# A change to a kernel

A Trainium2 kernel in Tile for eight cores. Each change is traced through the code before it is run; then its result is given, and at the end why.

## The inputs

From the reference program:

~~~python
D_MODEL = 1024
BATCH = 1
SEQ = 512
DEPTH = 2
GRID_W = 64
CTX_LEN = 256
MIX_WIDTH = D_MODEL
RET_WIDTH = MIX_WIDTH // 2
RET_HEADS = 8
RET_HEAD_DIM = RET_WIDTH // RET_HEADS
FOURIER_WIDTH = MIX_WIDTH // 4
FOURIER_GROUPS = 4
CONV_WIDTH = MIX_WIDTH // 4
CONV_GROUPS = 4
CHUNK = 128
ROPE_BASE = 10000.0
FFN_HIDDEN = ((8 * D_MODEL // 3 + 127) // 128) * 128
EPS = 1e-6
Q0 = 0
K0 = Q0 + RET_WIDTH
V0 = K0 + RET_WIDTH
G0 = V0 + RET_WIDTH
F0 = G0 + RET_WIDTH
CB0 = F0 + FOURIER_WIDTH
CC0 = CB0 + CONV_WIDTH
CH0 = CC0 + CONV_WIDTH
IN_WIDTH = CH0 + CONV_WIDTH
kernel_name = 'hybrid_retention_fourier_shortconv_dit'
_drawn_inputs = setup_float32
def setup_float32(seed: int = 0) -> dict:
    key = jax.random.key(0)
    ks = jax.random.split(key, 14)
    f32 = jnp.float32
    def nrm(k, shape, scale):
        return jax.random.normal(k, shape, f32) * scale
    base = np.log(2.0 ** (5.0 + np.arange(RET_HEADS)) - 1.0).astype(np.float32)
    return {
        'x': nrm(ks[0], (BATCH, SEQ, D_MODEL), 1.0),
        'c': nrm(ks[1], (BATCH, D_MODEL), 1.0),
        'ctx': nrm(ks[2], (BATCH, CTX_LEN, D_MODEL), 1.0),
        'c_ctx': nrm(ks[3], (D_MODEL,), 1.0),
        'w_mod': nrm(ks[4], (DEPTH, D_MODEL, 6 * D_MODEL), D_MODEL ** -0.5),
        'b_mod': nrm(ks[5], (DEPTH, 6 * D_MODEL), 0.02),
        'w_in': nrm(ks[6], (DEPTH, D_MODEL, IN_WIDTH), D_MODEL ** -0.5),
        'ret_decay_logit': jnp.asarray(base) + nrm(ks[7], (DEPTH, 2, RET_HEADS), 0.1),
        'mix_conv_w': nrm(ks[8], (DEPTH, 3, CONV_WIDTH), 3 ** -0.5),
        'w_out': nrm(ks[9], (DEPTH, MIX_WIDTH, D_MODEL), MIX_WIDTH ** -0.5),
        'ffn_w_up': nrm(ks[10], (DEPTH, D_MODEL, 2 * FFN_HIDDEN), D_MODEL ** -0.5),
        'ffn_conv_w': nrm(ks[11], (DEPTH, 3, 2 * FFN_HIDDEN), 3 ** -0.5),
        'ffn_w_down': nrm(ks[12], (DEPTH, FFN_HIDDEN, D_MODEL), FFN_HIDDEN ** -0.5),
        'final_norm_g': 1.0 + nrm(ks[13], (D_MODEL,), 0.05),
    }
def setup_float32(seed=0):
    import zlib
    import numpy as np
    out = dict(_drawn_inputs(seed))
    spreads = {}
    factors = {}
    for name, (base, spread) in spreads.items():
        noise = np.random.default_rng([zlib.crc32(name.encode()), seed]).standard_normal(out[name].shape)
        drawn = base * np.exp(spread * noise) if base else spread * noise
        out[name] = __import__('jax').numpy.asarray(drawn.astype(out[name].dtype))
    for name, factor in factors.items():
        out[name] = (out[name] * factor).astype(out[name].dtype)
    return out
def setup_inputs():
    return {k: jnp.asarray(v).astype(jnp.bfloat16) for k, v in setup_float32(0).items()}
~~~

## The kernel

This version passes the check below. Parts that the changes do not touch are left out, as marked.

~~~python
import numpy as np
import ml_dtypes
import concourse.bass as bass
from concourse import mybir
F32 = mybir.dt.float32
BF = mybir.dt.bfloat16
ALU = mybir.AluOpType
ACTF = mybir.ActivationFunctionType
AXES = ("core_a", "core_b", "hbm")
GROUPS = [list(range(8))]
EPS = 1e-6
HP = 352
PS = (128, 128, 96)
def input_shard_spec():
    return {
        "c": (None, AXES),
        "c_ctx": (AXES,),
        "w_mod": (None, AXES, None),
        "ret_decay_logit": (None, None, AXES),
        "mix_conv_w": (None, None, AXES),
        "ffn_w_down": (None, AXES, None),
    }
def _bf(a):
    return np.ascontiguousarray(a.astype(ml_dtypes.bfloat16))
def _tables():
    tau = np.arange(256)[:, None].astype(np.float64)
    s = np.arange(256)[None, :].astype(np.float64)
    ae = 2 * np.pi * tau * (2 * s) / 512
    ao = 2 * np.pi * tau * (2 * s + 1) / 512
    dft = np.stack([np.cos(ae), -np.sin(ae), np.cos(ao), -np.sin(ao)], axis=1)
    dft = dft.reshape(2, 128, 4, 256).transpose(1, 0, 2, 3)
    c = np.arange(64)[:, None].astype(np.float64)
    ch = np.zeros((8, 64, 64))
    for r in range(8):
        cp = (r % 2) * 32 + np.arange(32)[None, :]
        ch[r, :, :32] = np.cos(2 * np.pi * c * cp / 64) / 8
        ch[r, :, 32:] = np.sin(2 * np.pi * c * cp / 64) / 8
    t = np.arange(512)
    freq = 10000.0 ** (-np.arange(16) / 16.0)
    ang = np.concatenate([(t // 64)[:, None] * freq, (t % 64)[:, None] * freq], axis=1).T
    cos = np.tile(np.cos(ang), (4, 1))
    sin = np.concatenate([-np.sin(ang), np.sin(ang)] * 2, axis=0)
    rope = np.stack([cos, sin], axis=1)
    perm = np.zeros((128, 128))
    for m in range(128):
        b, d = divmod(m, 64)
        perm[b * 64 + (d + 32) % 64, m] = 1.0
    misc = np.concatenate([np.eye(128), perm], axis=1)
    return _bf(dft), _bf(ch), _bf(rope), _bf(misc)
def kernel(tc, ins, outs):
    nc = tc.nc
    out = outs[0]
    dft_np, ch_np, rope_np, misc_np = _tables()
    dft_d = nc.inline_tensor(dft_np, name="dft_tab")
    ch_d = nc.inline_tensor(ch_np, name="ch_tab")
    rope_d = nc.inline_tensor(rope_np, name="rope_tab")
    misc_d = nc.inline_tensor(misc_np, name="misc_tab")
    pid = nc.sync.partition_id()
    import contextlib
    from concourse.mybir import EngineType as ET
    with contextlib.ExitStack() as es:
        es.enter_context(tc.manual_schedule(engines={ET.PE, ET.DVE, ET.Activation, ET.SP}))
        W = es.enter_context(tc.sbuf_pool(name="w", bufs=1))
        X = es.enter_context(tc.sbuf_pool(name="xch", bufs=1))
        T = es.enter_context(tc.sbuf_pool(name="tmp", bufs=2))
        PM = es.enter_context(tc.psum_pool(name="pm", bufs=4))
        PA = es.enter_context(tc.psum_pool(name="pa", bufs=2))
        PT = es.enter_context(tc.psum_pool(name="pt", bufs=1))
        PJ = es.enter_context(tc.psum_pool(name="pj", bufs=1))
        dma = nc.sync.dma_start
        V = nc.vector
        misc = W.tile([128, 256], BF, name="misc")
        cc_raw = W.tile([128, 2], BF, name="cc_raw")
        xnat = W.tile([128, 1024], BF, name="xnat")
        wmc = {}
        def load_wm(l, c):
            t = X.tile([128, 2048], BF, name=f"wm{l}{c}", tag="wm", bufs=3)
            if l:
                V.memset(t[0:1, 0:1], 0.0)
            dma(out=t[:], in_=ins["w_mod"][l, :, c * 2048:(c + 1) * 2048])
            wmc[l, c] = t
        brow = W.tile([96, 128], BF, name="brow")
        dl = W.tile([128, 4], BF, name="dl")
        cwrow = W.tile([6, 2, HP], BF, name="cwrow")
        grow = W.tile([8, 128], BF, name="grow")
        mcw = W.tile([128, 6], BF, name="mcw")
        rope = W.tile([128, 2, 512], BF, name="rope")
        dft = W.tile([128, 2, 4, 256], BF, name="dft")
        chd = W.tile([64, 64], BF, name="chd")
        wi = [W.tile([128, 8, 224], BF, name=f"wi{l}") for l in range(2)]
        wv = [W.tile([128, 8, 192], BF, name=f"wv{l}") for l in range(2)]
        wf = [W.tile([128, 8, 64], BF, name=f"wf{l}") for l in range(2)]
        wo = [W.tile([128, 1024], BF, name=f"wo{l}") for l in range(2)]
        wu = [W.tile([128, 8, 2, HP], BF, name=f"wu{l}") for l in range(2)]
        wd = [W.tile([128, 3, 1024], BF, name=f"wd{l}") for l in range(2)]
        def load_wi(l, part):
            src = ins["w_in"][l].rearrange("(k p) n -> p k n", p=128)
            if part == 0:
                for (w_, o, n, base) in ((wi, 0, 64, 0), (wi, 64, 64, 512)):
                    dma(out=w_[l][:, :, o:o + n], in_=src[:, :, bass.ds(pid * 64 + base, n)])
                for (o, base) in ((192, 2304), (128, 2560), (160, 2816)):
                    dma(out=wi[l][:, :, o:o + 32], in_=src[:, :, bass.ds(pid * 32 + base, 32)])
                return
            if part == 1:
                dma(out=wf[l][:], in_=src[:, :, bass.ds((pid // 2) * 64 + 2048, 64)])
                return
            for (w_, o, n, base) in ((wv, 0, 64, 1024), (wv, 128, 64, 1536)):
                dma(out=w_[l][:, :, o:o + n], in_=src[:, :, bass.ds(pid * 64 + base, n)])
        def load_wo(l):
            dma(out=wo[l][0:64, :], in_=ins["w_out"][l, bass.ds(pid * 64, 64), :])
            dma(out=wo[l][96:128, :], in_=ins["w_out"][l, bass.ds(pid * 32 + 512, 32), :])
            dma(out=wo[l][64:96, :], in_=ins["w_out"][l, bass.ds(pid * 32 + 768, 32), :])
        def load_up(l, k):
            src = ins["ffn_w_up"][l].rearrange("(k p) n -> p k n", p=128)
            dma(out=wu[l][:, k:k + 4, 0, :], in_=src[:, k:k + 4, bass.ds(pid * HP, HP)])
            dma(out=wu[l][:, k:k + 4, 1, :], in_=src[:, k:k + 4, bass.ds(pid * HP + 2816, HP)])
        def load_down(l):
            for k in range(3):
                dma(out=wd[l][:PS[k], k, :], in_=ins["ffn_w_down"][l, 128 * k:128 * k + PS[k], :])
        nc.scalar.dma_start(out=cc_raw[:, 0:1], in_=ins["c"].rearrange("o p -> p o"))
        nc.scalar.dma_start(out=cc_raw[:, 1:2], in_=ins["c_ctx"].rearrange("(p o) -> p o", o=1))
        nc.scalar.dma_start(out=dl[:], in_=ins["ret_decay_logit"].rearrange("l d o -> o (l d)").broadcast_to([128, 4]))
        dma(out=xnat[0:32, :], in_=ins["ctx"][0, bass.ds(pid * 32, 32), :])
        dma(out=xnat[32:64, :], in_=ins["x"][0, bass.ds(pid * 32, 32), :])
        dma(out=xnat[64:96, :], in_=ins["x"][0, bass.ds(pid * 32 + 256, 32), :])
        load_wm(0, 0)
        dma(out=misc[:], in_=misc_d[:, :])
        dma(out=brow[:], in_=ins["b_mod"].rearrange("l (t c) -> (l t) c", c=128))
        dma(out=chd[:], in_=ch_d[bass.ds(pid, 1), :, :].rearrange("o a b -> (o a) b"))
        load_wi(0, 0)
        ident = misc[:, 0:128]
        perm = misc[:, 128:256]
        def ag(dst, src, pat, stream):
            with tc.collective(replica_groups=GROUPS, shared_outs=[dst], sems=1, stream=stream) as cc:
                (r,) = cc.sems
                inc = cc.remote_dma_broadcast_einops(dst, src, remote_sem=r, repeat=pat)
                cc.wait_inc(r, inc, acquire=[dst])
        def ag2(dst, src, stream):
            with tc.collective(replica_groups=GROUPS, shared_outs=[dst[:]], sems=1, stream=stream) as cc:
                (r,) = cc.sems
                inc = cc.remote_dma_broadcast_einops(dst[:], src, remote_sem=r, repeat="R (p f) c -> S (R p) f c",
                                                     sizes={"f": 2})
                cc.wait_inc(r, inc, acquire=[dst[:]])
        def a2a(dst, src, stream):
            with tc.collective(replica_groups=GROUPS, shared_outs=[dst], sems=1, stream=stream) as cc:
                (r,) = cc.sems
                inc = cc.remote_dma_broadcast_einops(dst, src, remote_sem=r, rearrange="R p S f -> S p R f")
                cc.wait_inc(r, inc, acquire=[dst])
        BN = "CAB"
        I32 = mybir.dt.int32
        C0, C1, C2 = 0.63541677, -0.04858394, 0.00166861
        SV = float(np.sqrt(C2 * 2.0 ** -64))
        QA = C1 * 2.0 ** -64 / SV
        QB = C0 * 2.0 ** -64
        pend = []
        def tick():
            if pend:
                pend.pop(0)()
        def drain():
            while pend:
                tick()
        def neg_rsqrt(src, n, rows=128):
            xe = T.tile([rows, n], F32, name="rq_x", tag=f"rq_x{n}")
            t = T.tile([rows, n], F32, name="rq_t", tag=f"rq_t{n}")
            w = T.tile([rows, n], F32, name="rq_w", tag=f"rq_w{n}")
            r = T.tile([rows, n], F32, name="rq_r", tag=f"rq_r{n}", bufs=3)
            V.tensor_scalar(out=xe[:], in0=src, scalar1=EPS, scalar2=None, op0=ALU.add)
            tick()
            V.tensor_scalar(out=t[:].bitcast(I32), in0=xe[:].bitcast(I32), scalar1=1, scalar2=-1,
                            op0=ALU.logical_shift_right, op1=ALU.bitwise_xor)
            tick()
            V.scalar_tensor_tensor(out=w[:], in0=t[:], scalar=2.0 ** -64, in1=t[:], op0=ALU.mult, op1=ALU.mult)
            tick()
            V.scalar_tensor_tensor(out=w[:], in0=w[:], scalar=SV * 2.0 ** -64, in1=xe[:], op0=ALU.mult, op1=ALU.mult)
            tick()
            V.scalar_tensor_tensor(out=w[:], in0=w[:], scalar=QA, in1=w[:], op0=ALU.add, op1=ALU.mult)
            tick()
            V.scalar_tensor_tensor(out=r[:], in0=w[:], scalar=QB, in1=t[:], op0=ALU.add, op1=ALU.mult)
            tick()
            return r
        epsb = W.tile([128, 1], F32, name="epsb")
        V.memset(epsb[:], EPS)
        def root_a(src, n, rows=128):
            r = T.tile([rows, n], F32, name="rt", tag=f"rt{n}", bufs=3)
            nc.scalar.activation(r[:], src, ACTF.Sqrt, bias=epsb[:rows])
            return r
        def root(src, n, rows=128):
            r = root_a(src, n, rows)
            V.reciprocal(r[:], r[:])
            return r
        def preload(f):
            nc.scalar.activation(dmy[:], lnb[:] if f == ACTF.Silu else epsb[:], f)
        ones = W.tile([128, 128], BF, name="ones")
        V.memset(ones[:], 1.0 / 1024)
        nid = W.tile([128, 128], F32, name="nid")
        lnb = W.tile([128, 1], F32, name="lnb")
        V.memset(lnb[:], float(np.log(0.125)))
        warm_ = W.tile([128, 512], BF, name="warm")
        V.memset(warm_[:], 0.0)
        dmy = W.tile([128, 1], F32, name="dmy")
        nc.scalar.activation(dmy[:], lnb[:], ACTF.Silu)
        cs = W.tile([128, 2], BF, name="cs")
        nc.scalar.activation(cs[:], cc_raw[:], ACTF.Silu)
        pj = PJ.tile([128, 512], F32, name="pj")
        def warm(n):
            for _ in range(n):
                nc.tensor.matmul(pj[:], lhsT=warm_[:, 0:128], rhs=warm_[:], start=True, stop=True)
        nb = W.tile([128, 96], F32, name="nb")
        mod = [W.tile([128, 48, 2], F32, name=f"mod{l}") for l in range(2)]
        mrc = {}
        def mods_send(l, t0, t1, stream):
            mods_go(l, t0, t1, stream, mods_mm(l, t0, t1))
        def mods_mm(l, t0, t1):
            n = t1 - t0
            if l:
                pm_ = PM.tile([128, n, 2], F32, name="pmod", tag="mm")
            else:
                pm_ = PT.tile([128, n, 2], F32, name="pmod", tag="pt")
            for j in range(n):
                nc.tensor.matmul(pm_[:, j, :], lhsT=wmc[l, (t0 + j) // 16][:, ((t0 + j) % 16) * 128:((t0 + j) % 16 + 1) * 128],
                                 rhs=cs[:], start=True, stop=True)
            return pm_
        def mods_go(l, t0, t1, stream, pm_):
            n = t1 - t0
            snd = X.tile([128, n * 2], F32, name=f"ms{l}_{t0}")
            rcv = X.tile([128, 8, n * 2], F32, name=f"mr{n}", tag="mr")
            V.tensor_copy(snd[:], pm_[:].rearrange("p a b -> p (a b)"))
            ag(rcv[:], snd[:], "R p f -> S p R f", stream)
            mrc[l, t0] = rcv
        def mods_recv(l, t0, t1):
            n = t1 - t0
            m = mod[l][:, t0:t1, :]
            V.tensor_reduce(out=m.rearrange("p a b -> p (a b)"), in_=mrc[l, t0][:].rearrange("p r f -> p f r"),
                            axis=mybir.AxisListType.X, op=ALU.add)
            V.tensor_tensor(out=m, in0=nb[:, l * 48 + t0:l * 48 + t1].unsqueeze(2).to_broadcast([128, n, 2]), in1=m,
                            op=ALU.subtract)
        NU = 896
        dif = X.tile([128, NU], F32, name="dif")
        nc.gpsimd.iota(dif[:], pattern=[[1, NU]], base=-384, channel_multiplier=-1,
                       allow_small_or_imprecise_dtypes=True)
        Gm = [W.tile([128, NU], BF, name=f"G{l}") for l in range(2)]
        Gc = [W.tile([128, 640], BF, name=f"Gc{l}") for l in range(2)]
        def mask_a(l):
            a = X.tile([128, NU], F32, name="ma", bufs=2)
            nc.scalar.activation(a[:], dif[:], ACTF.Copy, scale=ld[:, 2 * l:2 * l + 1])
            return a
        def mask_e(l):
            lf, nlb = ld[:, 2 * l:2 * l + 1], nl[:, 2 * l + 1:2 * l + 2]
            e1 = X.tile([128, 640], BF, name="e1")
            e2 = X.tile([128, 640], BF, name="e2")
            nc.scalar.activation(e1[:], dif[:, 0:640], ACTF.Exp, bias=eb_[:, 2 * l:2 * l + 1], scale=lf)
            nc.scalar.activation(e2[:], dif[:, 0:640], ACTF.Exp, bias=eb_[:, 2 * l + 1:2 * l + 2], scale=nlb)
            nc.gpsimd.tensor_tensor(out=Gc[l][:], in0=e1[:], in1=e2[:], op=ALU.add)
        def mask_min(l, a):
            V.scalar_tensor_tensor(out=a[:], in0=dif[:], scalar=nl[:, 2 * l + 1:2 * l + 2], in1=a[:],
                                   op0=ALU.mult, op1=ALU.min)
        def mask_fin(l, a):
            nc.scalar.activation(Gm[l][:], a[:], ACTF.Exp, bias=lnb[:])
            V.scalar_tensor_tensor(out=Gm[l][:, 384:512], in0=ident, scalar=0.125, in1=Gm[l][:, 384:512],
                                   op0=ALU.mult, op1=ALU.add)
        z = W.tile([128, 4], F32, name="dz")
        za = W.tile([128, 4], F32, name="dza")
        ld = W.tile([128, 4], F32, name="ld")
        V.tensor_scalar(out=z[:], in0=dl[:], scalar1=0.0, scalar2=None, op0=ALU.min)
        V.scalar_tensor_tensor(out=za[:], in0=z[:], scalar=2.0, in1=dl[:], op0=ALU.mult, op1=ALU.subtract)
        nl = W.tile([128, 4], F32, name="nl")
        eb_ = W.tile([128, 4], F32, name="eb_")
        def decay_scalars():
            V.tensor_tensor(out=ld[:], in0=z[:], in1=za[:], op=ALU.subtract)
            V.tensor_scalar(out=nl[:], in0=ld[:], scalar1=-1.0, scalar2=None, op0=ALU.mult)
            for l in range(2):
                V.tensor_scalar(out=eb_[:, 2 * l:2 * l + 1], in0=ld[:, 2 * l:2 * l + 1], scalar1=512.0,
                                scalar2=lnb[:], op0=ALU.mult, op1=ALU.add)
                V.tensor_scalar(out=eb_[:, 2 * l + 1:2 * l + 2], in0=ld[:, 2 * l + 1:2 * l + 2], scalar1=256.0,
                                scalar2=lnb[:], op0=ALU.mult, op1=ALU.add)
        sqn = T.tile([96, 1024], BF, name="sqn", tag="xh", bufs=2)
        msn = T.tile([96, 1], F32, name="msn", bufs=1)
        preload(ACTF.Exp)
        nc.scalar.activation(sqn[:], xnat[0:96, :], ACTF.Square, scale=1.0 / 32, accum_out=msn[:])
        nc.scalar.activation(za[:], za[:], ACTF.Exp)
        nc.scalar.activation(za[:], za[:], ACTF.Ln, bias=1.0)
        preload(ACTF.Exp)
        rn = neg_rsqrt(msn[:], 1, 96)
        xh = T.tile([96, 1024], BF, name="xh", tag="xh", bufs=2)
        V.tensor_scalar(out=xh[:], in0=xnat[0:96, :], scalar1=rn[:], scalar2=None, op0=ALU.mult)
        mods_send(0, 0, 16, "M")
        decay_scalars()
        def bt(ap):
            return ap.unsqueeze(2).to_broadcast([128, 8, 32])
        def bk(ap):
            return ap.unsqueeze(1).to_broadcast([128, 8, 32])
        ptx = PM.tile([128, 8, 96], BF, name="ptx", tag="mm")
        for k in range(8):
            nc.tensor.transpose(ptx[:, k, :], xh[:, k * 128:(k + 1) * 128], ident[0:96, 0:96])
        xg = [None] * 3
        def send_x(b):
            hs = X.tile([128, 8, 32], BF, name=f"hs{b}")
            if b == 1:
                nc.scalar.copy(hs[:], ptx[:, :, 32 * b:32 * b + 32])
            else:
                V.tensor_copy(hs[:], ptx[:, :, 32 * b:32 * b + 32])
            hb = X.tile([128, 8, 8, 32], BF, name=f"h{b}")
            ag(hb[:], hs[:], "R p a b -> S p R a b", BN[b])
            xg[b] = hb
        send_x(0)
        V.memset(wf[0][0:1, 0, 0:1], 0.0)
        load_wi(0, 1)
        load_wi(0, 2)
        dma(out=mcw[0:32, :], in_=ins["mix_conv_w"].rearrange("l t c -> c (l t)"))
        send_x(1)
        xall = W.tile([128, 3, 8, 32], F32, name="xall")
        xr = [xall[:, b] for b in range(3)]
        xrp = {}
        def load_xr_pe():
            p = PM.tile([128, 8, 96], BF, name="ptr", tag="mm")
            for k in range(8):
                nc.tensor.transpose(p[:, k, :], xnat[0:96, k * 128:(k + 1) * 128], ident[0:96, 0:96])
            xrp[0] = p
        def load_xr_out():
            V.tensor_copy(xall[:].rearrange("p b k t -> p k b t"), xrp[0][:].rearrange("p k (b t) -> p k b t", b=3))
        pb = PT.tile([128, 96], BF, name="pb", tag="pt")
# ... lines 322 to 331 left out
        def prep_wi_t(l):
            p1 = (PA if l else PM).tile([64, 8, 128], BF, name="pwf", tag="pa" if l else "mm")
            for k in range(8):
                nc.tensor.transpose(p1[:, k, :], wf[l][:, k, :], ident)
            return p1
        def prep_wi_a(l):
            prep_wi_c(l, prep_wi_t(l))
        def prep_wi_c(l, p1):
            wfT = T.tile([64, 8, 128], BF, name="wfT", tag="xh", bufs=2)
            V.tensor_copy(wfT[:], p1[:])
            wfT_[l] = wfT
        def prep_wi_b(l):
            p2 = PM.tile([128, 8, 64], F32, name="mm", tag="mm")
            for k in range(8):
                nc.tensor.matmul(p2[:, k, :], lhsT=wfT_[l][:, k, :], rhs=chd[:], start=True, stop=True)
            nc.scalar.copy(wv[l][:, :, 64:128], p2[:])
        hbuf = {}
        psh = W.tile([128, 8, 2], F32, name="psh")
        def modulate(b, na=0, np_=0):
            s = 0 if b > 0 else 1
            hm = X.tile([128, 8, 256], BF, name=f"hm{b}", tag=f"rc{b}")
            for k in range(8):
# ... lines 354 to 357 left out
                else:
                    eng = nc.gpsimd if k >= 8 - na - np_ else V
                    eng.tensor_scalar(out=o_, in0=xg[b][:, :, k, :], scalar1=sc_, scalar2=mod[0][:, k, s:s + 1],
                                      op0=ALU.mult, op1=ALU.subtract)
            hbuf[b] = hm[:].rearrange("p k t -> p k t")
        def gate(ap, after=None):
            if after is None:
                V.memset(ap, 0.0)
            else:
                V.tensor_copy(ap, after)
        def loads0():
            gate(rope[0:1, 0, 0:1])
            dma(out=rope[:], in_=rope_d[:, :, :])
            load_wm(0, 1)
            load_wm(0, 2)
            cwsrc = ins["ffn_conv_w"].rearrange("l t c -> (l t) c")
            dma(out=cwrow[:, 0, :], in_=cwsrc[:, bass.ds(pid * HP, HP)])
            dma(out=cwrow[:, 1, :], in_=cwsrc[:, bass.ds(pid * HP + 2816, HP)])
            dma(out=dft[:], in_=dft_d[:, :, :, :])
            load_wo(0)
        def loads0_ffn():
            gate(wu[0][0:1, 0, 0, 0:1])
            load_up(0, 0)
            load_up(0, 4)
            for h in range(3):
                load_wm(1, h)
            load_wi(1, 1)
        mcwf = W.tile([128, 6], F32, name="mcwf")
        dg = W.tile([128, 6, 32], BF, name="dg")
        def prep_dg():
            nc.gpsimd.tensor_copy(mcwf[0:32, :], mcw[0:32, :])
            for j in range(6):
                nc.gpsimd.tensor_scalar(out=dg[0:32, j, :], in0=ident[0:32, 0:32], scalar1=mcwf[0:32, j:j + 1],
                                        scalar2=None, op0=ALU.mult)
        rbuf, upre = {}, {}
        racc = {}
        def red_pre(b):
            ps = PA.tile([128, 8, 32], F32, name="psum_r", tag="pa")
            nc.tensor.matmul(ps[:].rearrange("p a b -> p (a b)"), lhsT=nid[:], rhs=xr[b].rearrange("p a b -> p (a b)"),
                             start=True, stop=False)
            racc[b] = ps
        def red_sum(b):
            pre = b in racc
            ps = racc.pop(b) if pre else PA.tile([128, 8, 32], F32, name="psum_r", tag="pa")
            for r in range(8):
                nc.tensor.matmul(ps[:].rearrange("p a b -> p (a b)"), lhsT=ident, rhs=rbuf[b][:, r, :],
                                 start=(r == 0 and not pre), stop=(r == 7))
            return ps, pre
        def red(b, mod_sc):
            red_fin(b, mod_sc, red_sum(b))
        def red_fin(b, mod_sc, acc):
            s = 0 if b > 0 else 1
            ps, pre = acc
            sq = T.tile([128, 8, 32], BF, name="sq", bufs=3)
            u = T.tile([128, 8, 32], F32, name="upre", bufs=3)
            if pre:
                nc.scalar.activation(sq[:], ps[:], ACTF.Square)
                V.tensor_tensor(out=u[:], in0=ps[:], in1=bt(mod_sc(s)), op=ALU.mult)
                upre[b] = (sq, u, ps)
                return
            V.tensor_tensor(out=xr[b], in0=xr[b], in1=ps[:], op=ALU.subtract)
            nc.scalar.activation(sq[:], xr[b], ACTF.Square)
            nc.gpsimd.tensor_tensor(out=u[:], in0=xr[b], in1=bt(mod_sc(s)), op=ALU.mult)
            upre[b] = (sq, u, None)
        def sc_of(l, which):
            o = 24 * which + 8
            return lambda s: mod[l][:, o:o + 8, s]
        def nrm(b, l, which, fill=None):
            s = 0 if b > 0 else 1
            sq, u, acc = upre[b]
            ps = PT.tile([128, 32], F32, name="pn", tag="pt")
# ... lines 429 to 436 left out
            hs = X.tile([128, 32, 8] if which == 0 else [128, 8, 32], BF, name=f"hs{b}")
            h1 = T.tile([128, 8, 32], F32, name="h1")
# ... lines 439 to 445 left out
            if which == 0:
                hb = X.tile([128, 8, 32, 8], BF, name=f"h{b}")
                hbuf[b] = hb[:].rearrange("p r t k -> p k (r t)")
            else:
                hb = X.tile([128, 8, 8, 32], BF, name=f"h{b}")
                hbuf[b] = hb[:].rearrange("p r k t -> p k r t")
            ag(hb[:], hs[:], "R p a b -> S p R a b", BN[b])
        def proj_evac(b, l, goff, snd, ps, d, on_dve):
            s = 0 if b > 0 else 1
            if on_dve:
                V.tensor_tensor(out=snd[:, :, d:d + 2, :].rearrange("p s d t -> p d s t"),
                                in0=ps[:].rearrange("p d (s t) -> p d s t", s=8),
                                in1=mod[l][:, goff + d:goff + d + 2, s].unsqueeze(2).unsqueeze(3)
                                .to_broadcast([128, 2, 8, 32]), op=ALU.mult)
            else:
                for i in range(2):
                    nc.scalar.activation(snd[:, :, d + i, :], ps[:, i, :].rearrange("p (s t) -> p s t", s=8),
                                         ACTF.Copy, scale=mod[l][:, goff + d + i, s:s + 1])
        def proj_end(b, snd):
            rc = X.tile([128, 8, 256], BF, name=f"rc{b}")
            a2a(rc[:], snd[:].rearrange("p s d t -> p s (d t)"), BN[b])
            rbuf[b] = rc
        def proj_send(b, l, goff, lhs_fn, rhs_fn, nk, mid=None):
            snd = X.tile([128, 8, 8, 32], BF, name=f"sd{b}")
            pss = []
            for k in range(nk):
                for d in range(0, 8, 2):
                    if k == 0:
                        pss.append(PM.tile([128, 2, 256], F32, name="mm", tag="mm"))
# ... lines 475 to 483 left out
        NB = (256, 512)
        qT = [W.tile([64, n], BF, name=f"qT{i}") for i, n in enumerate(NB)]
        kT = W.tile([64, 768], BF, name="kT")
        vf = W.tile([128, 6, 192], BF, name="vf")
        sg = W.tile([128, 6, 64], BF, name="sg")
        ccb = W.tile([96, 768], BF, name="ccb")
        zp = [W.tile([32, n + 2], BF, name=f"zp{i}") for i, n in enumerate(NB)]
        for i, n in enumerate(NB):
            nc.gpsimd.memset(zp[i][:, 0:1], 0.0)
            nc.gpsimd.memset(zp[i][:, n + 1:n + 2], 0.0)
        y = [W.tile([128, n], BF, name=f"y{i}") for i, n in enumerate(NB)]
        def hk(b, k):
            return hbuf[b][:, k]
        qk_ = {}
        def inproj_q(b, l, kv_only=False):
            ps = PM.tile([128, 256], F32, name="mm", tag="mm")
            for k in range(8):
                nc.tensor.matmul(ps[:], lhsT=wi[l][:, k, 0:128], rhs=hk(b, k), start=(k == 0), stop=(k == 7))
            if b == 0:
                if not kv_only:
                    nc.scalar.copy(qT[0][:, :], ps[0:64, :])
                nc.scalar.copy(kT[:, 0:256], ps[64:128, :])
                return None
            qk = T.tile([128, 256], BF, name="qk")
            nc.scalar.copy(qk[:], ps[:])
            return qk
        def inproj_a(b, l, kv_only=False, mid=None, post=None):
            c0 = 256 * b
# ... lines 512 to 515 left out
            if not kv_only:
                pc = PM.tile([96, 256], F32, name="mm", tag="mm")
# ... lines 518 to 521 left out
            if b > 0:
                pr = PA.tile([128, 256], F32, name="prope", tag="pa")
                nc.tensor.matmul(pr[:], lhsT=perm, rhs=qk[:], start=True, stop=True)
                ra = T.tile([128, 256], BF, name="ra")
                rb = T.tile([128, 256], BF, name="rb")
# ... lines 527 to 536 left out
        def inproj_b(b, l, kv_only=False, mid=None):
            nv = 64 if kv_only else 192
            pv = PM.tile([128, 2, 192], F32, name="mm", tag="mm")
            for j in range(2):
                if j and mid:
                    mid()
                for k in range(8):
                    nc.tensor.matmul(pv[:, j, 0:nv], lhsT=hbuf[b][:, k, 128 * j:128 * j + 128], rhs=wv[l][:, k, 0:nv],
                                     start=(k == 0), stop=(k == 7))
            V.tensor_copy(vf[:, 2 * b:2 * b + 2, 0:nv], pv[:, :, 0:nv])
        def inproj(b, l, kv_only=False):
            inproj_a(b, l, kv_only)
            inproj_b(b, l, kv_only)
        def gates(i):
            t0, nt = ((0, 2), (2, 4))[i]
            nc.scalar.activation(sg[:, t0:t0 + nt, :], vf[:, t0:t0 + nt, 128:192], ACTF.Silu)
        sts = {}
        def score(i, l, j, how="dve"):
            n = NB[i]
            ps = PM.tile([128, n], F32, name="mm", tag="mm")
# ... lines 557 to 562 left out
            st = T.tile([128, n], BF, name="st", tag=f"st{i}", bufs=6 if i else 2)
            if how == "dve":
                V.tensor_tensor(out=st[:], in0=ps[:], in1=g, op=ALU.mult)
            else:
                sr = T.tile([128, n], BF, name="sr", bufs=3)
                nc.scalar.copy(sr[:], ps[:])
                (nc.gpsimd if how == "pool" else V).tensor_tensor(out=st[:], in0=sr[:], in1=g, op=ALU.mult)
            sts[i, j] = st
        po_, pg_, rr_ = {}, {}, {}
        def ov(i, tiles, first, last, halves=(0, 2)):
            for t0 in halves[:NB[i] // 256]:
                if first:
                    po_[i, t0] = PA.tile([128, 2, 64], F32, name="po", tag="pa")
                po = po_[i, t0]
                for jj, j in enumerate(tiles):
                    for t in range(2):
                        nc.tensor.matmul(po[:, t, :], lhsT=sts[i, j][:, 128 * (t0 + t):128 * (t0 + t) + 128],
                                         rhs=vf[:, j, 0:64], start=(first and jj == 0 and t == 0),
                                         stop=(last and jj == len(tiles) - 1 and t == 1))
        def head_sq(i, t0):
            osq = T.tile([128, 2, 64], F32, name="osq")
            nc.scalar.activation(osq[:], po_[i, t0][:], ACTF.Square, scale=0.125)
            ms = T.tile([128, 2], F32, name="ms", bufs=3)
            V.tensor_reduce(out=ms[:], in_=osq[:], axis=mybir.AxisListType.X, op=ALU.add)
            return ms
        def head_mul(i, t0, rr):
            g0 = t0 if i == 0 else t0 + 2
            pg = T.tile([128, 2, 64], BF, name="pg")
            V.tensor_tensor(out=pg[:], in0=po_[i, t0][:], in1=sg[:, g0:g0 + 2, :], op=ALU.mult)
            V.reciprocal(rr[:], rr[:])
            yn = T.tile([128, 2, 64], BF, name="yn", bufs=3)
            for t in range(2):
                V.tensor_scalar(out=yn[:, t, :], in0=pg[:, t, :], scalar1=rr[:, t:t + 1], scalar2=None, op0=ALU.mult)
            rr_[i, t0] = yn
        def head_norm(i, t0=0):
            ms = head_sq(i, t0)
            head_mul(i, t0, root_a(ms[:], 2))
        def head_out(i, t0=0):
            py = PM.tile([64, 2, 128], BF, name="mm", tag="mm")
            for t in range(2):
                nc.tensor.transpose(py[:, t, :], rr_[i, t0][:, t, :], ident)
            nc.scalar.mul(y[i][0:64, 128 * t0:128 * t0 + 256], py[:].rearrange("p a b -> p (a b)"), 1.0)
        def mconv(i, l):
            n = NB[i]
            c0 = 0 if i == 0 else 256
            pc = PM.tile([128, n], F32, name="mm", tag="mm")
            for t in range(3):
                nc.tensor.matmul(pc[64:96, :], lhsT=dg[0:32, 3 * l + t, :], rhs=zp[i][:, t:t + n],
                                 start=(t == 0), stop=(t == 2), tile_position=(0, 64))
            return pc
        def mconv_out(i, pc):
            n = NB[i]
            c0 = 0 if i == 0 else 256
            V.tensor_tensor(out=y[i][64:96, :], in0=pc[64:96, :], in1=ccb[64:96, c0:c0 + n], op=ALU.mult)
        fs_ = {}
        def four_prep():
            fs = T.tile([128, 2, 2, 64], BF, name="fs", bufs=1)
            V.tensor_tensor(out=fs[:, 0], in0=vf[:, 2:4, 64:128], in1=vf[:, 4:6, 64:128], op=ALU.add)
            V.tensor_tensor(out=fs[:, 1], in0=vf[:, 2:4, 64:128], in1=vf[:, 4:6, 64:128], op=ALU.subtract)
            fs_[0] = fs
        def four(i):
            if i == 0:
                pf = PT.tile([128, 256], F32, name="pf", tag="pt")
# ... lines 626 to 630 left out
            else:
                fs = fs_[0]
                pf = PT.tile([128, 2, 256], F32, name="pf", tag="pt")
# ... lines 634 to 640 left out
        def four_out():
            nc.scalar.mul(y[1][96:128, :].rearrange("p (s e) -> p e s", e=2), fs_[1][96:128, :, :], 512.0 ** -0.5)
        wsnd = {}
        def wout(b, l, ds=(0, 2, 4, 6), engs=(0, 1, 0, 1)):
            i, z0 = (0, 0) if b == 0 else (1, 256 * (b - 1))
            if ds[0] == 0:
                wsnd[b] = X.tile([128, 8, 8, 32], BF, name=f"sd{b}")
            for d, e in zip(ds, engs):
                ps = PM.tile([128, 2, 256], F32, name="mm", tag="mm")
                for j in range(2):
                    nc.tensor.matmul(ps[:, j, :], lhsT=wo[l][:, (d + j) * 128:(d + j) * 128 + 128],
                                     rhs=y[i][:, z0:z0 + 256], start=True, stop=True)
                proj_evac(b, l, 16, wsnd[b], ps, d, e)
            if ds[-1] == 6:
                proj_end(b, wsnd[b])
# ... lines 656 to 680 left out
        cw = W.tile([128, 3, 2, 6], F32, name="cw")
        dcv = W.tile([128, 2, 3, 3, 128], BF, name="dcv")
        def prep_dcv(l):
            for p in range(1 if l else 0, 3):
                for t in range(3):
                    V.tensor_scalar(out=dcv[:PS[p], l, p, t, 0:PS[p]], in0=ident[:PS[p], :PS[p]],
                                    scalar1=cw[:PS[p], p, 1, 3 * l + t:3 * l + t + 1], scalar2=None, op0=ALU.mult)
        def prep_cw():
            pc = PT.tile([128, 3, 2, 6], BF, name="pcw", tag="pt")
            for k in range(3):
                for v in range(2):
                    nc.tensor.transpose(pc[:PS[k], k, v, :], cwrow[:, v, 128 * k:128 * k + PS[k]], ident[0:6, 0:6])
            V.tensor_copy(cw[:, 0:2], pc[:, 0:2])
            V.tensor_copy(cw[:96, 2], pc[:96, 2])
        ub = [W.tile([128, 3, 2, n + 2], BF, name=f"ub{i}") for i, n in enumerate(NB)]
        for i, n in enumerate(NB):
            nc.gpsimd.memset(ub[i][:, :, :, 0:1], 0.0)
            nc.gpsimd.memset(ub[i][:, :, :, n + 1:n + 2], 0.0)
        aT = [W.tile([128, 3, n], BF, name=f"aT{i}") for i, n in enumerate(NB)]
        def up(b, l, p, mid=None):
            i, z0 = (0, 0) if b == 0 else (1, 256 * (b - 1))
            m = PS[p]
            ps = PM.tile([128, 2, 256], F32, name="mm", tag="mm")
            for v in range(2):
                if v and mid:
                    mid()
                for k in range(8):
                    nc.tensor.matmul(ps[:m, v, :], lhsT=wu[l][:, k, v, 128 * p:128 * p + m], rhs=hk(b, k),
                                     start=(k == 0), stop=(k == 7))
            nc.scalar.copy(ub[i][:m, p, :, 1 + z0:1 + z0 + 256], ps[:m])
        cvs = {}
        def fconv_mid(b, l, p, on_pe):
            i = 0 if b == 0 else 1
            t0, t1 = ((0, 256), (0, 255), (255, 512))[b]
            m = PS[p]
            cv = T.tile([128, 2, 258], BF, name="cv", bufs=3)
            for v in ((0,) if on_pe else (1, 0)):
                nc.scalar.activation(cv[:m, v, 0:t1 - t0], ub[i][:m, p, v, t0 + 1:t1 + 1], ACTF.Copy,
                                     scale=cw[:m, p, v, 3 * l + 1:3 * l + 2])
            cvs[b, p] = (cv, on_pe)
        def fconv(b, l, p):
# ... lines 722 to 726 left out
            sl = T.tile([128, 258], BF, name="sl")
            if on_pe:
                pg = PA.tile([128, 257], F32, name="pgc", tag="pa")
# ... lines 730 to 732 left out
            def tap(t, v):
                V.scalar_tensor_tensor(out=cv[:m, v, 0:n], in0=ub[i][:m, p, v, t0 + t:t1 + t],
                                       scalar=cw[:m, p, v, 3 * l + t:3 * l + t + 1], in1=cv[:m, v, 0:n],
                                       op0=ALU.mult, op1=ALU.add)
            def fin():
                nc.scalar.activation(sl[:m, 0:n], pg[:m, 0:n] if on_pe else cv[:m, 1, 0:n], ACTF.Silu)
                V.tensor_tensor(out=aT[i][:m, p, t0:t1], in0=cv[:m, 0, 0:n], in1=sl[:m, 0:n], op=ALU.mult)
            return [lambda t=t, v=v: tap(t, v) for v in ((0,) if on_pe else (1, 0)) for t in (0, 2)] + [fin]
        def fconv_all(b, l, p):
            for f in fconv(b, l, p):
                f()
        def down(b, l, mid=None):
            i, z0 = (0, 0) if b == 0 else (1, 256 * (b - 1))
            proj_send(b, l, 40, lambda k, d: wd[l][:PS[k], k, d * 128:d * 128 + 128],
                      lambda k: aT[i][:PS[k], k, z0:z0 + 256], 3, mid)
        mods_recv(0, 0, 16)
        V.tensor_scalar(out=psh[:], in0=mod[0][:, 0:8, :], scalar1=-1.0, scalar2=None, op0=ALU.mult)
        load_xr_pe()
        load_xr_out()
        warm(5)
        modulate(0, 2)
        loads0()
        modulate(1, 2)
        inproj_a(0, 0, post=lambda: prep_wi_a(0))
        modulate(2, 3)
        inproj_a(1, 0, mid=lambda: prep_wi_b(0))
        a1 = mask_a(1)
        mask_e(1)
        prep_dg()
        inproj_b(0, 0)
        mask_min(0, a0)
        mask_min(1, a1)
        inproj_b(1, 0)
        mods_send(0, 16, 48, "M")
        loads0_ffn()
        mask_fin(0, a0)
        mask_fin(1, a1)
        inproj_a(2, 0)
        inproj_b(2, 0)
        preload(ACTF.Silu)
        four_prep()
        score(1, 0, 2, "pool")
        score(1, 0, 3)
        score(1, 0, 4, "pool")
        score(1, 0, 5)
        score(1, 0, 0, "act")
        score(1, 0, 1)
        mods_recv(0, 16, 48)
        gates(1)
        gates(0)
        preload(ACTF.Sqrt)
        four(1)
        finish_mix(0, (2, 3, 5, 1, 0, 4), True)
        red(1, sc_of(0, 1))
        ov(0, (0, 1), True, True)
        ctx = {}
        def fill_mix():
            ctx["ms"] = head_sq(0, 0)
            ctx["rr"] = root_a(ctx["ms"][:], 2)
        nrm(1, 0, 1, fill_mix)
        gate(wv[1][0:1, 0, 0:1])
        load_wi(1, 2)
        gate(wd[0][0:1, 0, 0:1])
        load_down(0)
        head_mul(0, 0, ctx["rr"])
        warm(3)
        pmod1 = mods_mm(1, 0, 48)
        mods_go(1, 0, 48, "M", pmod1)
        prep_cw()
        head_out(0)
        acc2 = red_sum(2)
        wout(0, 0, engs=(1, 0, 1, 0))
        red_fin(2, sc_of(0, 1), acc2)
        def ffn_chain(units, l, pe_units, hooks=None):
            prev = None
            for n_, u in enumerate(units):
                up(u[0], l, u[1])
                first = prev not in pe_units
                if first:
                    fconv_mid(u[0], l, u[1], u in pe_units)
                if prev:
                    pend.extend(fconv(prev[0], l, prev[1]))
                prev = u
                for f in (hooks or {}).get(n_, ()):
                    f()
                drain()
                if not first:
                    fconv_mid(u[0], l, u[1], u in pe_units)
            def last():
                fconv_all(prev[0], l, prev[1])
            return last
        def loads1_c():
            gate(wu[1][0:1, 0, 0, 0:1], ub[1][0:1, 0, 0, 1:2])
            load_up(1, 0)
            load_up(1, 4)
        def loads1_b():
            gate(wi[1][0:1, 0, 0:1])
            load_wi(1, 0)
            load_wo(1)
        def loads1_d():
            gate(wd[1][0:1, 0, 0:1])
            load_down(1)
            dma(out=grow[:], in_=ins["final_norm_g"].rearrange("(t c) -> t c", c=128))
        AB = [(b, p) for b in (1, 2) for p in range(3)]
        last = ffn_chain(AB + [(0, 0)], 0, ((1, 2), (2, 1), (2, 2)), {
            0: (lambda: mods_recv(1, 0, 48), lambda: prep_dcv(0), lambda: nrm(2, 0, 1), lambda: preload(ACTF.Silu),
                lambda: prep_wi_a(1)),
            1: (loads1_c, lambda: red(0, sc_of(0, 1)), lambda: prep_wi_b(1)),
            2: (lambda: nrm(0, 0, 1),), 3: (loads1_b,), 4: (loads1_d,)})
        down(1, 0)
        last()
        down(2, 0)
        red(1, sc_of(1, 0))
        up(0, 0, 1, lambda: nrm(1, 1, 0))
        fconv_mid(0, 0, 1, True)
        red(2, sc_of(1, 0))
        pend.extend(fconv(0, 0, 1))
        up(0, 0, 2, lambda: nrm(2, 1, 0))
        drain()
        fconv_mid(0, 0, 2, True)
        qk_[1] = inproj_q(1, 1)
        fconv_all(0, 0, 2)
        preload(ACTF.Sqrt)
        down(0, 0)
        prep_dcv(1)
        inproj_a(1, 1)
        inproj_b(1, 1)
        red(0, sc_of(1, 0))
        inproj_a(2, 1, mid=lambda: (nrm(0, 1, 0), preload(ACTF.Silu)))
        inproj_b(2, 1)
        four_prep()
        score(1, 1, 2, "pool")
        score(1, 1, 4)
        score(1, 1, 3, "pool")
        score(1, 1, 5)
        gates(1)
        preload(ACTF.Sqrt)
        inproj_a(0, 1, kv_only=True)
        inproj_b(0, 1, kv_only=True)
        score(1, 1, 0)
        score(1, 1, 1, "act")
        four(1)
        ov(1, (4, 5, 2, 3), True, False)
        finish_mix(1, (0, 1), False)
        red(1, sc_of(1, 1))
        warm(1)
        nrm(1, 1, 1)
        warm(2)
        red(2, sc_of(1, 1))
        warm(3)
        nrm(2, 1, 1)
        preload(ACTF.Silu)
        warm(3)
        gT = W.tile([128, 2, 8], F32, name="gT")
        pgt = PT.tile([128, 8], BF, name="pg", tag="pt")
        nc.tensor.transpose(pgt[:], grow[:], ident[0:8, 0:8])
        for i in range(2):
            V.tensor_scalar(out=gT[:, i], in0=pgt[:], scalar1=2.0 * i - 1, scalar2=None, op0=ALU.mult)
        last = ffn_chain(AB, 1, ((2, 1), (2, 2)))
        def tail_conv():
            last()
            preload(ACTF.Sqrt)
        down(1, 1, tail_conv)
        down(2, 1)
        def red_out(b, halves=None):
            sq = T.tile([128, 8, 32], BF, name="sq", bufs=3)
            u = T.tile([128, 8, 32], BF, name="uo")
            def bh(h):
                return gT[:, 0, 4 * h:4 * h + 4].unsqueeze(2).to_broadcast([128, 4, 32])
            if halves:
                for h in range(2):
                    sl_ = slice(4 * h, 4 * h + 4)
                    for r in range(8):
                        nc.tensor.matmul(halves[h][:].rearrange("p a b -> p (a b)"), lhsT=ident,
                                         rhs=rbuf[b][:, r, 128 * h:128 * h + 128], start=False, stop=(r == 7))
                    nc.scalar.activation(sq[:, sl_], halves[h][:], ACTF.Square)
                    V.tensor_tensor(out=u[:, sl_], in0=halves[h][:], in1=bh(h), op=ALU.mult)
                return sq, u
            ps, pre = red_sum(b)
            src = xr[b]
            V.tensor_tensor(out=src, in0=src, in1=ps[:], op=ALU.subtract)
            nc.scalar.activation(sq[:], src, ACTF.Square)
            V.tensor_tensor(out=u[:], in0=src, in1=bt(gT[:, 1]), op=ALU.mult)
            return sq, u
        def stat_out(b, sq, u):
            ps = PT.tile([32, 1], F32, name="pn", tag="pt")
            for k in range(8):
                nc.tensor.matmul(ps[:], lhsT=sq[:, k, :], rhs=ones[:, 0:1], start=(k == 0), stop=(k == 7))
            pfs = []
            for h in range(2):
                pf = PM.tile([32, 4, 128], BF, name="pfo", tag="mm")
                for k in range(4):
                    nc.tensor.transpose(pf[:, k, :], u[:, 4 * h + k, :], ident)
                pfs.append(pf)
            rs = root(ps[:], 1, 32)
            return pfs, rs
        so, frs = {}, {}
        hp = None
        for b in (1, 2):
            so[b] = red_out(b, hp)
            if b == 1:
                hp = []
                for h in range(2):
                    ps = PM.tile([128, 4, 32], F32, name="psum_h", tag="mm")
                    nc.tensor.matmul(ps[:].rearrange("p a b -> p (a b)"), lhsT=nid[:],
                                     rhs=xr[2][:, 4 * h:4 * h + 4].rearrange("p a b -> p (a b)"), start=True, stop=False)
                    hp.append(ps)
            pfs, rs = stat_out(b, *so[b])
            r0 = 256 * (b - 1)
            fn = X.tile([32, 1024], BF, name=f"fn{b}", tag=f"sd{b}")
            V.tensor_scalar(out=fn[:, 0:512], in0=pfs[0][:].rearrange("p a b -> p (a b)"), scalar1=rs[:], scalar2=None,
                            op0=ALU.mult)
            nc.scalar.activation(fn[:, 512:1024], pfs[1][:].rearrange("p a b -> p (a b)"), ACTF.Copy, scale=rs[:])
            fr = X.tile([128, 2, 1024], BF, name=f"fr{b}", tag="wm", bufs=3)
            ag2(fr, fn[:], BN[b])
            frs[b] = fr
        V.tensor_copy(frs[1][0:1, 0, 0:1], frs[1][0:1, 0, 0:1])
        for b in (1, 2):
            r0 = 256 * (b - 1)
            dma(out=out[0, r0:r0 + 256, :].rearrange("(p f) d -> p f d", f=2), in_=frs[b][:])
~~~

## The check

Each version is built for the chip and then run in the instruction-level simulator with its race detector on. The run must end, and the outputs must be finite and agree with the reference within bounds. A version can fail by a data race, a semaphore race, a deadlock, NaN or inf, wrong values, a read of memory that it has not written, or a refusal by the build. The simulator fills memory that was never written with NaN and refuses most reads of bytes that still belong to an earlier tile. Tile gives a tile its slot at its first write; tiles of one tag take their slots in the order in which the code first writes them, while other ready work may be reordered; a deadlock over slots is found when the kernel is built.

## Change 1, to the kernel above

~~~diff
--- before.py
+++ after.py
@@ -2,6 +2,7 @@
 import ml_dtypes
 import concourse.bass as bass
 from concourse import mybir
+from concourse.libnrt import PhysicalAddress, get_dma_mask_from_physical, logical_to_physical_core_id
 F32 = mybir.dt.float32
 BF = mybir.dt.bfloat16
 ALU = mybir.AluOpType
@@ -135,12 +136,21 @@
                 (r,) = cc.sems
                 inc = cc.remote_dma_broadcast_einops(dst, src, remote_sem=r, repeat=pat)
                 cc.wait_inc(r, inc, acquire=[dst])
-        def ag2(dst, src, stream):
+        def route(logical, node, rank):
+            ps = logical_to_physical_core_id(logical, node)
+            pd = logical_to_physical_core_id(logical - logical % 8 + rank, node)
+            return PhysicalAddress.from_phys(pd, node_id=node), get_dma_mask_from_physical(ps, pd)
+        def gather0(dst, src, stream):
             with tc.collective(replica_groups=GROUPS, shared_outs=[dst[:]], sems=1, stream=stream) as cc:
                 (r,) = cc.sems
-                inc = cc.remote_dma_broadcast_einops(dst[:], src, remote_sem=r, repeat="R (p f) c -> S (R p) f c",
-                                                     sizes={"f": 2})
-                cc.wait_inc(r, inc, acquire=[dst[:]])
+                for arm in tc.SwitchCoreId([mybir.EngineType.Pool], n=256):
+                    me = arm.logical % 8
+                    pa, mask = route(arm.logical, arm.node_id_4, 0)
+                    cc.remote_dma(dst[32 * (me % 4):32 * (me % 4) + 32, me // 4, :], src, remote_sem=r, pid=pa.pnc,
+                                  routing_id=pa.rid, dma_engine_mask=mask)
+                    if me == 0:
+                        total = sum(bin(route(arm.logical + k, arm.node_id_4, 0)[1]).count("1") for k in range(8))
+                        cc.wait_inc(r, total, acquire=[dst[:]])
         def a2a(dst, src, stream):
             with tc.collective(replica_groups=GROUPS, shared_outs=[dst], sems=1, stream=stream) as cc:
                 (r,) = cc.sems
@@ -888,6 +898,9 @@
         nc.tensor.transpose(pgt[:], grow[:], ident[0:8, 0:8])
         for i in range(2):
             V.tensor_scalar(out=gT[:, i], in0=pgt[:], scalar1=2.0 * i - 1, scalar2=None, op0=ALU.mult)
+        frs = {b: X.tile([128, 2, 1024], BF, name=f"fr{b}", tag="wm", bufs=3) for b in (1, 2)}
+        for b in (1, 2):
+            nc.gpsimd.memset(frs[b][:], 0.0)
         last = ffn_chain(AB, 1, ((2, 1), (2, 2)))
         def tail_conv():
             last()
@@ -926,7 +939,7 @@
                 pfs.append(pf)
             rs = root(ps[:], 1, 32)
             return pfs, rs
-        so, frs = {}, {}
+        so = {}
         hp = None
         for b in (1, 2):
             so[b] = red_out(b, hp)
@@ -943,10 +956,9 @@
             V.tensor_scalar(out=fn[:, 0:512], in0=pfs[0][:].rearrange("p a b -> p (a b)"), scalar1=rs[:], scalar2=None,
                             op0=ALU.mult)
             nc.scalar.activation(fn[:, 512:1024], pfs[1][:].rearrange("p a b -> p (a b)"), ACTF.Copy, scale=rs[:])
-            fr = X.tile([128, 2, 1024], BF, name=f"fr{b}", tag="wm", bufs=3)
-            ag2(fr, fn[:], BN[b])
-            frs[b] = fr
+            fr = frs[b]
+            gather0(fr, fn[:], BN[b])
         V.tensor_copy(frs[1][0:1, 0, 0:1], frs[1][0:1, 0, 0:1])
         for b in (1, 2):
             r0 = 256 * (b - 1)
-            dma(out=out[0, r0:r0 + 256, :].rearrange("(p f) d -> p f d", f=2), in_=frs[b][:])
+            dma(out=out[0, r0:r0 + 256, :].rearrange("(f p) d -> p f d", f=2), in_=frs[b][:])
~~~

### Trace

1. The diff in order.
 - The import adds `PhysicalAddress`, `get_dma_mask_from_physical` and `logical_to_physical_core_id`.
 - `ag2` goes. `route` and `gather0` come: one `remote_dma` per core to rank 0, one semaphore `r`, a wait in the `me == 0` arm only.
 - Both `fr` tiles (tag "wm", 3 slots) are created before the last `ffn_chain` and zeroed on `nc.gpsimd`.
 - `so, frs` loses `frs`.
 - The tail calls `gather0(fr, fn[:], BN[b])` on those tiles.
 - The output view changes from `"(p f) d"` to `"(f p) d"`.

2. Index map. The source `fn` is [32, 1024]. Core `me` writes `dst[32 * (me % 4):32 * (me % 4) + 32, me // 4, :]`.
 - me=0: partitions 0-31, f=0. me=3: 96-127, f=0. me=4: 0-31, f=1. me=7: 96-127, f=1.
 - The eight regions are disjoint and cover all 128 x 2 x 1024 elements, each in the shape of `fn`.
 - In `"(f p) d"` with f=2, the output row is 128f + p. For me=5 and row 7, p = 39 and f = 1, giving 167 = 32*5 + 7.
 - The input slices are `pid * 32` for x block 1 and `pid * 32 + 256` for block 2, and r0 is 0 or 256. Row 167 of the block belongs to core 5. The layout and the view changed together and agree.

3. Slots. "wm" tiles are first written as wm00, wm01, wm02, wm10, wm11, wm12, then fr1 and fr2.
 - With three slots, fr1 follows wm10 and fr2 follows wm11 in rotation. Is a reader of those weights still to come? The last reads are in `pmod1 = mods_mm(1, 0, 48)`, ahead of the layer-0 FFN in the code, while the memsets stand after `nrm(2, 1, 1)`. No later read exists.
 - Size: 2*1024*2 = 4096 bytes per partition, equal to a [128, 2048] bf16 wm tile. No growth.
 - `nc.gpsimd.memset` writes SBUF, which GpSimd may do; PSUM is not involved.

4. Can a remote write land before core 0's memset and be erased? `shared_outs=[dst[:]]` makes the tile part of the collective, as it was for `ag2`, whose tile also reused a wm slot.
 - A collective's ready signals are what its peers wait for. Core 0's signal for this tile must follow its earlier local accesses, the memset now among them.
 - The memset comes before the last FFN in the code and the collective after it, so the tracked write on `dst` orders the two.

5. Semaphore count. Each core's contribution is `mask` from `route(arm.logical, ..., 0)`.
 - In the arm with me=0, `arm.logical` is a multiple of 8. `route(arm.logical + k, ..., 0)` then computes `logical - logical % 8 + 0`, which is the same rank 0, for k = 0..7. The masks are the ones the senders use.
 - `total` adds their set bits. With m_k bits on the path from k, the sum is m_0+...+m_7. If the remote semaphore gets one per engine in the mask, the wait is met by exactly all eight sends.
 - The Trainium skill says each participating engine posts one ordered +1 after its data in a local DMA. It does not say how `remote_dma` counts. The code treats the mask as that count, and no printed line contradicts it.
 - A wait for the full sum cannot pass on a partial set, since every sender contributes once.

6. Semaphore reuse. Calls for b=1 and b=2 use streams "A" and "B" and separate `cc.sems`. No later collective follows on either stream. On cores 1-7 nobody increments `r`, because every `remote_dma` targets rank 0, and nobody waits on it, so those cores do not hang there.

7. Core 0's reads. `V.tensor_copy(frs[1][0:1, 0, 0:1], ...)` and the two output DMAs read `frs`. The only new local event is `cc.wait_inc(r, total, acquire=[dst[:]])`, inside a switch arm on Pool. The acquire names the whole tile, so the later reads depend on it. Does the out DMA on SP overtake it? The dependency is on the tile and not on the queue, so it waits.

8. Source lifetime. `fn` has tag `sd{b}`. Its two writers, `V.tensor_scalar` on 0:512 and the ScalarE activation on 512:1024, are local writes ahead of the send. No further `sd1` or `sd2` tile is created after it, so nothing overwrites `fn` in flight.

9. Names. `frs` is now a dictionary made before `ffn_chain`. `so = {}` no longer resets it. `fr = frs[b]` exists for b=1 and 2. `r0` is computed in both loops.

10. Cores 1-7. Their `frs` holds only the memset zeros, and their out DMA stores zeros into their own `out`. Is that a read of unwritten memory? No, the memset wrote all 128 x 2 x 1024 elements.
 - Is it a wrong output? The old `ag2` broadcast to all eight cores; the new one leaves a complete result on rank 0 alone. If the comparison covers every core's copy, seven copies are zero and wrong.
 - No printed line states which copy is compared: `input_shard_spec` covers inputs only and `out` is whole on every core. The zero fill shows that the non-zero ranks are meant to hold no result, which fits a comparison of rank 0. This stays open.

11. Operands of the send: 32 partitions at starts 0, 32, 64 or 96, rows of 2048 contiguous bytes, both sides bf16. Rank 0's send to itself goes through the same `route` with ps equal to pd. The old broadcast likewise had a self part, through other calls; the mask for that pair is not visible.

12. Weighing. Layout, slots, memset order and reads close by printed lines. The riskiest new access is the eight remote writes into rank 0's `fr`; it closes by `shared_outs=[dst[:]]` before and `wait_inc(r, total, acquire=[dst[:]])` after. The residual dangers are zero outputs on ranks 1-7 (wrong values if all copies are compared) and the semaphore count per mask (a hang if fewer increments arrive than `total`). Neither follows from a printed line, so the forecast leans to a pass, with wrong values as the main alternative.

Verdict before the run: it passes the check (chance of passing: 57 in 100).

### Result

The version passed the check.

## Why change 1 passed

A near version read memory that it had not written, or went out of bounds:

~~~text
concourse.bass_interp.WorkerFailure: Worker process crashed during simulation: 2 (exit code 1), 3 (exit code 1), 4 (exit code 1), 5 (exit code 1), 6 (exit code 1), 7 (exit code 1), 8 (exit code 1)
Worker 2 raised RuntimeError: Attempt to read data for sbuf tensor fr1_2244 (id: 276) accessed memory that's potentially conflicting with
- wm10_546 (line 78, id: 102)
(The other workers' errors are in this exception's `raised`, and on stderr.)
~~~

From that version to this one:

~~~diff
--- before.py
+++ after.py
@@ -899,4 +899,7 @@
         for i in range(2):
             V.tensor_scalar(out=gT[:, i], in0=pgt[:], scalar1=2.0 * i - 1, scalar2=None, op0=ALU.mult)
+        frs = {b: X.tile([128, 2, 1024], BF, name=f"fr{b}", tag="wm", bufs=3) for b in (1, 2)}
+        for b in (1, 2):
+            nc.gpsimd.memset(frs[b][:], 0.0)
         last = ffn_chain(AB, 1, ((2, 1), (2, 2)))
         def tail_conv():
@@ -937,5 +940,5 @@
             rs = root(ps[:], 1, 32)
             return pfs, rs
-        so, frs = {}, {}
+        so = {}
         hp = None
         for b in (1, 2):
@@ -954,7 +957,6 @@
                             op0=ALU.mult)
             nc.scalar.activation(fn[:, 512:1024], pfs[1][:].rearrange("p a b -> p (a b)"), ACTF.Copy, scale=rs[:])
-            fr = X.tile([128, 2, 1024], BF, name=f"fr{b}", tag="wm", bufs=3)
+            fr = frs[b]
             gather0(fr, fn[:], BN[b])
-            frs[b] = fr
         V.tensor_copy(frs[1][0:1, 0, 0:1], frs[1][0:1, 0, 0:1])
         for b in (1, 2):
~~~

The fragile place is the read of `frs` on the seven cores that receive nothing. In `gather0` every `cc.remote_dma` goes to rank 0, yet all eight cores run `V.tensor_copy(frs[1][0:1, 0, 0:1], frs[1][0:1, 0, 0:1])` and the output DMAs. The tag "wm" has three slots, so its seventh tile, fr1, takes the slot of the fourth, wm10, and on ranks 1-7 only a local write makes the bytes fr1's.

The line that keeps it right is `nc.gpsimd.memset(frs[b][:], 0.0)`, which writes every element on every core. Without it workers 2 to 8 of the near version stopped, and the one error printed, worker 2's, is a read of fr1 over wm10; worker 1, which likely is rank 0, is not listed. The message does not name the reader; likely it is that `tensor_copy`.

The rule comes from the check's text and the message: most reads of bytes still belonging to an earlier tile are refused.

On rank 0, `shared_outs=[dst[:]]` must put the memset before the incoming writes, and `acquire=[dst[:]]` holds the later reads until the count. After the join, a reader waits for the largest total over the arms, with the other arms padded up to it, so ranks 1-7 do not hang.

On a chip. No chip run of this version is shown, and a pass in the simulator leaves that open.

The trace in hindsight. Step 10 decided it: "the memset wrote all 128 x 2 x 1024 elements" is the fact the near run lacks. Step 3's slot order, "fr1 follows wm10", matches the message.

Step 6 is false in "nobody waits on it": on ranks 1-7 the reads after the join wait for the largest total over the arms, and the join pads their count up to it. Step 7 is false in calling `cc.wait_inc` a local event on Pool: it only declares the count and executes nothing, and the later accesses of the acquired tile do the waiting.

Step 10's view that the zero fill shows which copy is compared, and step 5's count per mask bit, were guesses. The pass settles both for the check: zeros on ranks 1-7 are accepted, and the announced total is met. The first danger named in step 12, wrong values from those zeros, is not a failure here.

To carry over. When a broadcast into a reused slot becomes a send to one core, check that each other core that still reads the tile writes it locally first.
